# A change to a kernel

A Trainium2 kernel in raw Bass. Each change is traced through the code before it is run; then its result is given, and at the end why.

## The inputs

From the reference program:

~~~python
D_MODEL = 1024
BATCH = 1
SEQ = 512
DEPTH = 2
N_A_LAYERS = DEPTH // 2
N_B_LAYERS = DEPTH - N_A_LAYERS
SSM_EXPAND = 2
D_INNER = SSM_EXPAND * D_MODEL
SSM_HEAD_DIM = 64
SSM_HEADS = D_INNER // SSM_HEAD_DIM
SSM_GROUPS = 4
SSM_STATE = 128
CONV_WIDTH = 4
CHUNK = 256
CONV_DIM = D_INNER + 2 * SSM_GROUPS * SSM_STATE
SSM_IN_DIM = D_INNER + CONV_DIM + SSM_HEADS
MLA_HEADS = 16
QK_NOPE = 64
QK_ROPE = 32
V_HEAD = 64
Q_LORA = 384
KV_LORA = 256
ROPE_BASE = 10000.0
Q_BLOCK = 128
MLA_IN_DIM = Q_LORA + MLA_HEADS * V_HEAD
EPS = 1e-6
DEPTH_2 = 1
CHUNK_2 = 128
A_WIDTH = D_MODEL
A_HEADS = 8
A_HEAD_DIM = A_WIDTH // A_HEADS
B_WIDTH = D_MODEL
B_GROUPS = 16
B_GROUP_DIM = B_WIDTH // B_GROUPS
CONV_WIDTH_2 = 3
D_FF = ((8 * D_MODEL // 3 + 127) // 128) * 128
N_IN = 2 * A_WIDTH + 3 * B_WIDTH + 2 * D_MODEL
_drawn_inputs = setup_inputs
def setup_inputs(seed=0):
    out = dict(first_inputs(seed))
    for name, value in second_inputs(seed + 1).items():
        if name != "x":
            out[name + "_2"] = value
    return out
def setup_inputs(seed=0):
    import zlib
    import numpy as np
    out = dict(_drawn_inputs(seed))
    spreads = {}
    factors = {'g_pre': 3.906,
     'ssm_conv_b': 4.161,
     'ssm_g_out': 6.064,
     'kv_g_in': 8.0,
     'kv_g_latent': 8.0,
     'mla_g_q': 8.0,
     'g_final': 82.313,
     'sgu_norm_2': 100.375,
     'sgu_b_2': 92.041,
     'ffn2_norm_2': 20.116,
     'ssm_D': 2.926,
     'ffn1_norm_2': 8.0,
     'mix_norm_2': 3.879,
     'conv_w_2': 3.138,
     'w_proj_b_2': 3.172}
    for name, (base, spread) in spreads.items():
        noise = np.random.default_rng([zlib.crc32(name.encode()), seed]).standard_normal(out[name].shape)
        drawn = base * np.exp(spread * noise) if base else spread * noise
        out[name] = __import__('jax').numpy.asarray(drawn.astype(out[name].dtype))
    for name, factor in factors.items():
        out[name] = (out[name] * factor).astype(out[name].dtype)
    return out
~~~

## The kernel

This version passes the check below. Parts that the changes do not touch are left out, as marked.

~~~python
from collections import defaultdict
from contextlib import ExitStack
import numpy as np
import concourse.bass as bass
from concourse import mybir
F32 = mybir.dt.float32
F32R = mybir.dt.float32r
BF16 = mybir.dt.bfloat16
I32 = mybir.dt.int32
ACT = mybir.ActivationFunctionType
ALU = mybir.AluOpType
AX = mybir.AxisListType
D = 1024
S = 512
KT = D // 128
EPS = 1e-6
# ... lines 17 to 19 left out
AHEAD = NS - 1
N_CONST = 17
EARLY = [32, 36, 16, 17, 18, 0, 1, 19, 2]
BIG = -3.0e38
SCALE = 96 ** -0.5
MAGIC = 12582912.0
PI = float(np.float32(np.pi)) - 2e-7
OFF = [0, 512, 896, 1152]
# ... lines 28 to 33 stand in the diff
        ("sgu_norm", 8), ("conv_w2", 24), ("ffn2_norm", 8), ("final_norm", 8), ("dt_bias", 1), ("A_log", 1),
        ("inv", 1), ("sign", 1)]
def vec_columns():
    at, out = 0, {}
    for name, n in VECS:
        out[name] = (at, n)
        at += n
# ... lines 41 to 157 left out
    tile(19, [(5, ("spread", 1)), (7, ("tok", 0))])
# ... lines 159 to 190 left out
class Sem:
# ... lines 192 to 194 left out
    def next(self):
        self.n += 1
        return self.h, self.n
# ... lines 198 to 201 left out
    def up(self):
        self.n += 1
        return self.h
class Waits:
    def __init__(self, engine):
        self.engine = engine
        self.met = {}
    def wait_ge(self, sem, value):
        if self.met.get(sem.name, 0) < value:
            self.met[sem.name] = value
            self.engine.wait_ge(sem, value)
class Banks:
    def __init__(self):
        self.bank, self.full, self.empty, self.before, self.top = {}, {}, {}, {}, {}
    def place(self, key, bank, full, empty):
        self.bank[key], self.full[key], self.empty[key] = bank, full, empty
        self.before[key] = self.top.get(bank)
        self.top[bank] = key
class Ring:
    def __init__(self, ids):
        self.ids, self.at = ids, 0
    def next(self):
        b = self.ids[self.at % len(self.ids)]
        self.at += 1
        return b
class Squares:
# ... lines 228 to 230 left out
    def add(self, key):
# ... lines 232 to 244 left out
def build_in(nc, dr, out, top):
    def sem(name):
        return top.enter_context(nc.semaphore(name))
# ... lines 248 to 256 left out
    H = sb("H", [128, KT, S])
    SQ = [sb(f"SQ{i}", [128, S]) for i in range(2)]
    ACC = sb("ACC", [128, S])
    TB = sb("TB", [128, S])
    RS = sb("RS", [128, S])
    cols, nv = vec_columns()
    vec = sb("vec", [128, nv])
    ident = sb("ident", [128, 128])
    ones = sb("ones", [128, 128])
    identb = sb("identb", [128, 128], BF16)
    mneg = sb("mneg", [128, 128], BF16)
    SV, SS, RN, RQ, RT, RP, GV, GW, GN = [sb(n, [128, 4]) for n in ("SV", "SS", "RN", "RQ", "RT", "RP", "GV", "GW",
                                                                     "GN")]
    gain2 = sb("gain2", [128, KT])
    PB = [top.enter_context(nc.psum_tensor(f"pb{i}", [128, S], F32)) for i in range(8)]
# ... lines 272 to 280 left out
    before = low("before", [128, 128], F32, ph2)
# ... lines 282 to 343 left out
    def col(name, i=0):
        at = cols[name][0] + i
        return vec[:, at:at + 1]
    s_raw = [sem(f"s_raw{i}") for i in range(NR)]
    s_x = [sem(f"s_x{i}") for i in range(KT)]
    s_dw = sem("s_dw")
    s_vec, s_pos, s_bias, s_ws, s_out = sem("s_vec"), sem("s_pos"), sem("s_bias"), sem("s_ws"), sem("s_out")
    s_hi, s_lo, s_unit = sem("s_hi"), sem("s_lo"), sem("s_unit")
    s_xhi, s_xlo = sem("s_xhi"), sem("s_xlo")
    s_res = sem("s_res")
    s_sq, s_fold, s_sums, s_sv = sem("s_sq"), sem("s_fold"), sem("s_sums"), sem("s_sv")
    s_groot, s_root, s_spread, s_rs, s_vroot = [sem("s_" + n) for n in ("groot", "root", "spread", "rs", "vroot")]
    s_const, s_warm = sem("s_const"), sem("s_warm")
    s_xsq, s_xall = sem("s_xsq"), sem("s_xall")
    a_step, v_step, g_step = Chain(sem("s_act_step")), Chain(sem("s_dve_step")), Chain(sem("s_pool_step"))
    s_dww, s_dtraw, s_dtev, s_dtabs, s_dtexp, s_dt = [sem("s_dt" + n) for n in ("w", "raw", "ev", "abs", "exp", "")]
    s_nega, s_cum, s_prior, s_pv = sem("s_nega"), sem("s_cum"), sem("s_prior"), sem("s_pv")
    s_cm, s_hq, s_chh, s_chl = sem("s_cm"), sem("s_hq"), sem("s_chh"), sem("s_chl")
    s_flip, s_nct, s_cmt = sem("s_flip"), sem("s_nct"), sem("s_cmt")
    s_u, s_conv, s_silu = sem("s_u"), sem("s_conv"), sem("s_silu")
    s_mix, s_cb, s_tok, s_xd = sem("s_mix"), sem("s_cb"), sem("s_tok"), sem("s_xd")
    s_dec, s_ll, s_mul, s_y, s_yn = sem("s_dec"), sem("s_ll"), sem("s_mul"), sem("s_y"), sem("s_yn")
    s_zed, s_zsilu, s_zg, s_ynorm = sem("s_zed"), sem("s_zsilu"), sem("s_zg"), sem("s_ynorm")
    s_yhi, s_ylo = sem("s_yhi"), sem("s_ylo")
    s_rotarg, s_sin, s_rot = sem("s_rotarg"), sem("s_sin"), sem("s_rot")
    s_craw, s_kr, s_krope, s_ckhi, s_cklo = [sem("s_" + n) for n in ("craw", "kr", "krope", "ckhi", "cklo")]
    s_cqhi, s_cqlo = sem("s_cqhi"), sem("s_cqlo")
    s_rk, s_tq, s_sg, s_sgs, s_v, s_vt = sem("s_rk"), sem("s_tq"), sem("s_sg"), sem("s_sgs"), sem("s_v"), sem("s_vt")
    s_qp, s_qe, s_qt, s_kh = sem("s_qp"), sem("s_qe"), sem("s_qt"), sem("s_kh")
    s_sc, s_low, s_exp, s_tot = sem("s_sc"), sem("s_low"), sem("s_exp"), sem("s_tot")
    s_pwd, s_pwa, s_turn, s_pt = sem("s_pwd"), sem("s_pwa"), sem("s_turn"), sem("s_pt")
    s_val, s_ot, s_gain, s_mlo = sem("s_val"), sem("s_ot"), sem("s_gain"), sem("s_mlo")
    s_hn, s_ga, s_gs, s_up, s_hg, s_hhi, s_hlo = [sem("s_" + n) for n in ("hn", "ga", "gs", "up", "hg", "hhi", "hlo")]
    s_vg, s_vsq, s_vgn, s_ug, s_ugg = [sem("s_" + n) for n in ("vg", "vsq", "vgn", "ug", "ugg")]
# ... lines 378 to 383 stand in the diff
    POOL_LO = range(unit["qa", 0], unit["qb", 3] + 1)
    DVE_HI = range(unit["qa", 0], unit["mla_out", 1] + 1)
    steps, last_gates, tail = ssm_steps()
    convs = [x[1] for x in steps if x[0] == "conv"]
    conv_no = {n: i for i, n in enumerate(convs)}
    spreads = {n: i for i, n in enumerate(("x", "g0", "g1", "g2", "g3", "kv", "ck", "cq", "both", "first", "mix", "f2",
                                           "fin0", "fin1"))}
    sums_no = {n: i + 1 for i, n in enumerate(("x", "g0", "g1", "g2", "g3", "kv", "ck", "cq", "m1", "m2", "mx", "f2",
                                               "fin0", "fin1"))}
    rooted = {n: (s_root, i + 1) for i, n in enumerate(("x", "kv", "first", "both", "mx", "f2", "fin0", "fin1"))}
    rooted.update({n: (s_groot, i + 1) for i, n in enumerate(("g0", "g1", "g2", "g3", "ck", "cq"))})
    rooted["mix"] = rooted["mx"]
    root_of = {"both": RQ, "ck": RT, **{n: GN for n in ("g0", "g1", "g2", "g3", "cq")}}
    taken = {n: i + 1 for i, n in enumerate(("x", "g0", "g1", "g2", "g3", "kv", "ck", "cq", "m", "m2", "mx", "f2", "fin0",
# ... lines 398 to 402 left out
    sizes = {"g0": 4, "g1": 4, "g2": 4, "g3": 4, "kv": 8, "ck": 2, "cq": 3, "m1": 8, "m2": 8, "mx": 8, "f2": 8,
             "fin": 7}
# ... lines 405 to 415 left out
    bk = Banks()
    ring, tring, cring = Ring([4, 5, 0, 1, 7, 6, 0, 3, 0]), Ring([2, 3]), Ring([4, 5])
    for what, n, *more in steps:
        if what == "tile":
            if n == 2:
                tring = Ring([2, 7])
            if n == 33:
                ring = Ring([1, 0])
# ... lines 424 to 462 left out
    ring = Ring([0, 1, 2, 4])
# ... lines 464 to 468 left out
    ring = Ring([4, 5, 6, 0, 1])
# ... lines 470 to 497 left out
    ring = Ring([7, 1, 0])
    place_project(-1)
    ring = Ring([7, 1])
    for h in range(18):
        if h == 1:
            ring = Ring([0, 1])
# ... lines 504 to 521 left out
    ring = Ring([4, 5, 6, 1, 2])
    for n in range(3, 8):
        bk.place(("mo", n), ring.next(), whole("mla_out", n), (s_res, 8 + n + 1))
    def place_ffn(f):
        ring = Ring([0, 1, 2, 4, 5, 6, 7] if f == 0 else [1, 2, 4, 5, 6, 7, 0])
        name = f"ffn{f + 1}"
        for j in range(2 * FT):
            up, t = j % 2, j // 2
            bk.place((name, up, t), ring.next(), whole(name + "_in", FT * up + t),
                     (s_up if up else s_ga, FT * f + t + 1))
            if f == 0 and j == 1:
                bk.place("sum m", 3, (s_sums, sums_no["m2"]), (s_sv, taken["m2"]))
            if f == 0 and j == READY[0]:
                bk.place("spread both", 3, (s_spread, spreads["both"] + 1), (s_rs, 3))
            if f == 0 and j == READY[0] + 2:
                bk.place("spread first", 3, (s_spread, spreads["first"] + 1), (s_hn, 8))
            if f == 1 and j == 0:
                bk.place("sum f2", 3, (s_sums, sums_no["f2"]), (s_sv, taken["f2"]))
            if f == 1 and j == READY[1]:
                bk.place("spread f2", 3, (s_spread, spreads["f2"] + 1), (s_rs, 5))
        for c in range(KT if f == 0 else KT - 1):
            bk.place((name, 2, c), ring.next(), whole(name + "_out", 3 * c + 2), (s_res, 16 * (f + 1) + c + 1))
# ... lines 544 to 552 stand in the diff
            bk.place(("vg", hf, i), ((4, 5, 6, 7), (0, 1, 2, 4))[hf][i], whole("mix_v", 4 * hf + 3),
                     (s_vg, 4 * hf + i + 1))
        if hf == 0:
            bk.place("sum mx", 3, (s_sums, sums_no["mx"]), (s_sv, taken["mx"]))
        else:
            bk.place("spread mix", 3, (s_spread, spreads["mix"] + 1), (s_rs, 4))
    ring, mring = Ring([5, 6, 7]), Ring([0, 1, 2, 4])
    for j in range(10):
        if j < 8:
            bk.place(("ug", j), ring.next(), whole("mix_in", j), (s_ug, j + 1))
        if j >= 2:
            bk.place(("mt", j - 2), mring.next(), (s_mt, j - 1), (s_g1, j - 1))
    ring = Ring([0, 1, 2, 4, 5, 6, 7])
    for j in range(8):
        bk.place(("c1", j), ring.next(), whole("mix_in", 16 + j), (s_c1, j + 1))
        bk.place(("mid", j), ring.next(), whole("mix_in", 24 + j), (s_mid, j + 1))
        bk.place(("cw", j), ring.next(), whole("mix_in", 8 + j), (s_cwx, j + 1))
    for j in range(8):
        for p in range(2):
            bk.place(("e", j, p), ring.next(), whole("mix_in", 32 + 8 * p + j), (s_e, 2 * j + p + 1))
            bk.place(("proj", j, p), ring.next(), whole(("proj_a", "proj_b")[p], j), (s_proj, 2 * j + p + 1))
# ... lines 574 to 584 left out
    def _(e):
        w = Waits(e)
        e.dma_start(H[:, 0, :], dr["x"][0]).then_inc(s_x[0], 16)
        for j in range(len(seq)):
# ... lines 589 to 592 left out
            if j == 0:
                for t in range(1, KT):
                    e.dma_start(H[:, t, :], dr["x"][t]).then_inc(s_x[t], 16)
            if j == unit["ffn1_out", 23] + AHEAD + NR:
                w.wait_ge(*whole("ffn1_out", 23))
                w.wait_ge(s_xlo, tile_x(5, 7))
                w.wait_ge(s_sq, sq.square["mx", 7])
                e.dma_start(BB[:, :], dr["sgu_b"]).then_inc(s_bias, 16)
# ... lines 601 to 610 stand in the diff
        w = Waits(e)
        n_unit = [0]
        def take(name, n):
            j = unit[name, n]
            assert j == n_unit[0]
            n_unit[0] += 1
            w.wait_ge(s_lo, j + 1)
            return wr[j % NS], wl[j % NS]
        def opened(key):
            old = bk.before[key]
            if old is not None:
                w.wait_ge(*bk.empty[old])
            return PB[bk.bank[key]]
# ... lines 624 to 627 left out
        def sums(key, at=0, bank=None):
            b = "sum " + (key if bank is None else bank)
            o = opened(b) if at == 0 else PB[bk.bank[b]]
# ... lines 631 to 639 left out
        def spread(key):
# ... lines 641 to 645 left out
            m.then_inc(s_spread, 1)
# ... lines 647 to 657 left out
        def ssm_side(what, *m):
# ... lines 659 to 667 left out
            elif what == "flip":
# ... lines 669 to 672 left out
                e.transpose(o[:, 128:256], CM[:, :], ident[:, :]).then_inc(s_flip, 1)
# ... lines 674 to 751 left out
        def latents():
# ... lines 753 to 777 left out
            for hf in range(2):
                for i in range(4):
# ... lines 780 to 782 left out
                    tk = slice(128 * i, 128 * i + 128)
# ... lines 784 to 824 left out
        def turn_most(h):
            w.wait_ge(s_pwd, h + 1)
            w.wait_ge(s_pwa, h + 1)
            turn(opened(("pt", h, 0)), h, 0, 0).then_inc(s_turn, 1)
# ... lines 829 to 831 left out
        def turn_rest(h):
            turn(opened(("pt", h, 2)), h, 2, 0).then_inc(s_turn, 1)
# ... lines 834 to 885 left out
        def ffn(f):
            name = f"ffn{f + 1}"
            def side(j):
# ... lines 889 to 891 left out
                if f == 0 and j == READY[0]:
                    spread("both")
                if f == 0 and j == READY[0] + 2:
                    spread("first")
                if f == 1 and j == 0:
                    sums("f2")
                if f == 1 and j == READY[1]:
                    spread("f2")
# ... lines 900 to 902 left out
            for c in range(KT if f == 0 else KT - 1):
                o = opened((name, 2, c))
                for n in range(3):
                    r, l = take(name + "_out", 3 * c + n)
                    for k in range(8 if n < 2 else 6):
                        t = 8 * n + k
                        w.wait_ge(s_hlo, FT * f + t + 1)
# ... lines 910 to 923 stand in the diff
            w.wait_ge(*rooted[f"fin{p}"])
# ... lines 925 to 938 stand in the diff
                        parts.append(take("ffn2_out", 21 + t // 8))
                    r, l = parts[t // 8]
                    w.wait_ge(s_hlo, FT + t + 1)
                    s = slice(128 * (t % 8), 128 * (t % 8) + 128)
                    m = three(o[:, tk], r[:, s], l[:, s], HRS[1][:, t, tk], HLS[1][:, t, tk], t == 0, t == FT - 1)
                m.then_inc(s_last, 1)
            last_sums(1)
            last_spread(1)
        def second_mixer():
            for hf in range(2):
                for k in range(4):
                    r, l = take("mix_v", 4 * hf + k)
                    for t in (2 * k, 2 * k + 1):
                        c = slice(512 * (t % 2), 512 * (t % 2) + 512)
                        if t == 6 and hf == 0:
                            sums("mx")
                        if t == 6 and hf == 1:
                            spread("mix")
                        w.wait_ge(s_xlo, tile_x(5, t))
                        for i in range(4):
                            o = opened(("vg", hf, i)) if t == 0 else PB[bk.bank["vg", hf, i]]
                            tk = slice(128 * i, 128 * i + 128)
# ... lines 961 to 998 left out
    def _(e):
# ... lines 1000 to 1002 left out
        def hi():
# ... lines 1004 to 1011 left out
            e.activation(wr[j % NS][:, 0:width(j)], raw[j % NR][:, 0:width(j)], ACT.Copy).then_inc(s_hi, 1)
        def square(key, src, gain=1.0):
            i = sq.slot.get(key)
            if i is None:
                e.activation(accs[key[0]][:, :], src, ACT.Square, scale=gain).then_inc(s_sq, 1)
# ... lines 1017 to 1019 left out
            e.activation(SQ[i][:, :], src, ACT.Square, scale=gain).then_inc(s_sq, 1)
        def x_hi(t, src, gain):
            if gain is None:
                e.activation(XR[:, t, :], src, ACT.Copy).then_inc(s_xhi, 1)
            else:
                e.activation(XR[:, t, :], src, ACT.Copy, scale=gain).then_inc(s_xhi, 1)
# ... lines 1026 to 1038 left out
        def side(what, *m):
            if what == "prior":
                w.wait_ge(s_cm, 1)
                e.activation(HQ[:, :], CM[:, :], ACT.Copy).then_inc(s_hq, 1)
# ... lines 1043 to 1046 left out
            elif what == "flip":
                w.wait_ge(*bk.full["flip"])
                e.activation(CMT[:, :, :].rearrange("p a b -> p (a b)"), PB[3][:, 128:256], ACT.Copy).then_inc(c.up(), 1)
# ... lines 1050 to 1052 left out
                e.activation(DTT[:, :, :].rearrange("p a b -> p (a b)"), PB[3][:, 0:128], ACT.Copy).then_inc(s_nct, 1)
        def decays(q):
            for h in (2 * q, 2 * q + 1):
                v = LL[q % 2][:, h % 2, :]
                o = PB[bk.bank["decay", h]]
                w.wait_ge(*bk.full["decay", h])
# ... lines 1059 to 1071 left out
                e.activation(diag, diag, ACT.Exp, scale=-1.0).then_inc(s_ll, 1)
        def y_hi(t):
            w.wait_ge(s_ynorm, t + 1)
            e.activation(YR[:, t, :], YN[:, t, :], ACT.Copy).then_inc(s_yhi, 1)
        def after_residual(stage, n, session, st, gain):
            w.wait_ge(s_res, 8 * stage + n + 1)
# ... lines 1078 to 1080 left out
        def first_mixer():
            done = False
            for what, n, *more in steps:
# ... lines 1084 to 1091 left out
                elif what == "dt" and n == 1:
                    w.wait_ge(s_dtabs, 1)
                    e.activation(T1[:, :], T1[:, :], ACT.Exp, scale=-1.0).then_inc(s_dtexp, 1)
# ... lines 1095 to 1131 left out
        def latents():
# ... lines 1133 to 1143 left out
            for i, n in enumerate(MLA_ORDER):
                hi()
                if i == 0:
                    for t in range(2):
                        w.wait_ge(s_craw, t + 1)
                        w.wait_ge(s_rot, 1)
                        e.activation(CK[:, 0, t, :], craw[t], ACT.Copy, scale=col("kv_g_latent", t)).then_inc(s_ckhi, 1)
                        square(("ck", t), craw[t])
                if n < 3:
                    w.wait_ge(s_craw, 3 + n)
                    e.activation(CQ[:, 0, n, :], craw[2 + n], ACT.Copy, scale=col("g_q", n)).then_inc(s_cqhi, 1)
# ... lines 1155 to 1159 left out
            for hf in range(2):
                hi()
                for i in range(4):
                    w.wait_ge(*bk.full["v", hf, i])
                    w.wait_ge(s_groot, 5)
                    e.activation(VT[:, i, 512 * hf:512 * hf + 512], PB[bk.bank["v", hf, i]][:, :], ACT.Copy,
                                 scale=RT[:, i:i + 1]).then_inc(s_vt, 1)
        def turned(h, piece, b, c0, c1):
# ... lines 1168 to 1170 left out
            e.activation(PT[h % 2][:, c0:c1], PB[b][:, 0:c1 - c0], ACT.Copy).then_inc(s_pt, 1)
        def attention():
            hi()
            hi()
            for h in range(18):
# ... lines 1176 to 1186 left out
                if h < 16:
# ... lines 1188 to 1191 left out
                    for i, b, at in ((3, 2, 0), (2, 3, 0), (0, 3, 384), (1, 4, 0)):
                        n = 128 * (i + 1)
                        e.activation(pp[:, POFF[i]:POFF[i] + n], PB[b][:, at:at + n], ACT.Exp, bias=sm[:, 1, i:i + 1],
                                     scale=SCALE, accum_out=sm[:, 2, i:i + 1]).then_inc(s_exp, 1)
# ... lines 1196 to 1202 left out
            for n in range(6):
                hi()
                w.wait_ge(s_res, 8 + n + 1)
# ... lines 1206 to 1208 left out
            w.wait_ge(s_res, 15)
# ... lines 1210 to 1212 left out
            w.wait_ge(s_res, 16)
# ... lines 1214 to 1218 left out
        def ffn(f, gain):
            for j in range(2 * FT):
                hi()
                for i in ffn_turn(f, j):
# ... lines 1223 to 1226 left out
                    else:
                        w.wait_ge(s_hg, FT * f + t + 1)
                        e.activation(HRS[f][:, t, :], UPS[f][t % 2][:, :], ACT.Copy).then_inc(s_hhi, 1)
# ... lines 1230 to 1234 left out
        def second_mixer():
            for hf in range(2):
                for k in range(4 + hf):
                    hi()
                for i in range(4):
                    part = VG[:, i, 512 * hf:512 * hf + 512]
                    w.wait_ge(*bk.full["vg", hf, i])
                    w.wait_ge(*rooted["mx"])
                    e.activation(part, PB[bk.bank["vg", hf, i]][:, :], ACT.Gelu_apprx_tanh,
                                 scale=RN[:, i:i + 1]).then_inc(s_vg, 1)
                    w.wait_ge(s_vg, 4 * hf + i + 1)
                    e.activation(SQ[i % 2][:, :], part, ACT.Square, accum_out=vs[:, i, hf:hf + 1]).then_inc(s_vsq, 1)
            for j in range(10):
                if 1 <= j < 8:
                    hi()
                if j >= 2:
                    i = (j - 2) % 3
                    w.wait_ge(s_gu, j - 1)
                    e.activation(YA[:, 0, j - 2, :], G1[i][:, :], ACT.Copy).then_inc(s_yahi, 1)
# ... lines 1254 to 1256 left out
            for j in range(8):
# ... lines 1258 to 1260 left out
                e.activation(YB[:, 0, j, :], CW[j % 2][:, :], ACT.Copy).then_inc(s_ybhi, 1)
            for j in range(8):
# ... lines 1263 to 1269 left out
                e.activation(MG[:, 0, j, :], CW[j % 2][:, :], ACT.Copy).then_inc(s_mghi, 1)
# ... lines 1271 to 1276 left out
        e.activation(RQ[:, :], RQ[:, :], ACT.Square)
        w.wait_ge(s_vec, 16)
        for t in range(KT):
            w.wait_ge(s_x[t], 16)
            x_hi(t, H[:, t, :], col("g_pre0", t))
            if t == 0:
                hi()
        for t in range(KT):
            if t == 2:
                hi()
            e.activation(xsq[t], H[:, t, :], ACT.Square).then_inc(s_xsq, 1)
        hi()
        e.activation(negA[:, :], col("A_log"), ACT.Exp).then_inc(c.up(), 1)
        first_mixer()
        latents()
        attention()
# ... lines 1293 to 1305 stand in the diff
        c = v_step
        n_lo = [0]
        def lo():
            j = n_lo[0]
            n_lo[0] += 1
            if j >= len(seq):
                return
            if j in DVE_HI:
# ... lines 1314 to 1323 left out
        def fold(*key):
# ... lines 1325 to 1329 left out
            e.tensor_tensor(acc[:, :], acc[:, :], SQ[i][:, :], ALU.add).then_inc(s_fold, 1)
# ... lines 1331 to 1340 left out
        def newton(dst, done, k=slice(0, 4)):
            e.tensor_scalar(dst[:, k].bitcast(I32), SV[:, k].bitcast(I32), -0.5, float(0x5F3759DF), ALU.mult,
                            ALU.add).then_inc(c.up(), 1)
            for i in range(3):
                w.wait_ge(c.h, c.n)
                e.scalar_tensor_tensor(out=SS[:, k], in0=dst[:, k], scalar=1.0, in1=dst[:, k], op0=ALU.mult,
                                       op1=ALU.mult).then_inc(c.up(), 1)
                w.wait_ge(c.h, c.n)
                e.scalar_tensor_tensor(out=SS[:, k], in0=SS[:, k], scalar=-0.5, in1=SV[:, k], op0=ALU.mult,
                                       op1=ALU.mult).then_inc(c.up(), 1)
                w.wait_ge(c.h, c.n)
                m = e.scalar_tensor_tensor(out=dst[:, k], in0=SS[:, k], scalar=1.5, in1=dst[:, k], op0=ALU.add,
                                           op1=ALU.mult)
                m.then_inc(done if i == 2 and done is not None else c.up(), 1)
        def root(key, n=D):
            w.wait_ge(*bk.full["sum " + key])
            e.tensor_scalar(SV[:, :], PB[3][:, 0:4], 1.0 / n, EPS, ALU.mult, ALU.add).then_inc(s_sv, 1)
            w.wait_ge(s_sv, taken[key])
            newton(RN, s_root)
        def row_scale(key):
            b = bk.bank["spread " + key]
            w.wait_ge(*bk.full["spread " + key])
            e.tensor_copy(RS[:, :], PB[b][:, :]).then_inc(s_rs, 1)
        def sum_of(key, n):
            w.wait_ge(*bk.full["sum " + key])
            if key != "g0":
                w.wait_ge(s_groot, rooted[key][1] - 1)
            e.tensor_scalar(GV[:, :], PB[bk.bank["sum " + key]][:, 0:4], 1.0 / n, EPS, ALU.mult, ALU.add).then_inc(s_sv, 1)
        def softplus():
            b = PB[bk.bank["dt"]]
            w.wait_ge(*bk.full["dt"])
# ... lines 1372 to 1377 left out
            e.tensor_scalar(DT[:, :], DT[:, :], col("dt_bias"), None, ALU.add).then_inc(c.up(), 1)
# ... lines 1379 to 1381 left out
        def softplus_end():
            w.wait_ge(s_dtexp, 1)
            e.tensor_scalar(T2[:, :], T1[:, :], 2.0, None, ALU.add).then_inc(c.up(), 1)
            w.wait_ge(c.h, c.n)
            e.reciprocal(T3[:, :], T2[:, :]).then_inc(c.up(), 1)
# ... lines 1387 to 1401 left out
            e.scalar_tensor_tensor(out=DT[:, :], in0=T3[:, :], scalar=2.0, in1=DT[:, :], op0=ALU.mult,
                                   op1=ALU.add).then_inc(s_dt, 1)
# ... lines 1404 to 1407 left out
            e.tensor_tensor_scan(CM[:, :], T2[:, :], T1[:, :], 0.0, ALU.mult, ALU.add).then_inc(s_cum, 1)
# ... lines 1409 to 1416 left out
        def side(what, *m):
# ... lines 1418 to 1421 left out
            elif what == "prior":
                w.wait_ge(*bk.full["prior"])
                e.tensor_copy(prior[:, :], PB[3][:, 0:1]).then_inc(s_pv, 1)
                w.wait_ge(s_pv, 1)
                e.tensor_scalar(CM[:, :], CM[:, :], prior[:, 0:1], None, ALU.add).then_inc(s_cm, 1)
# ... lines 1427 to 1433 left out
            elif what == "mix":
                g, k = m
                n = S - 128 * k
                w.wait_ge(*bk.full["mix", g, k])
                e.tensor_tensor(CB[g % 2][:, OFF[k]:OFF[k] + n], PB[bk.bank["mix", g, k]][:, 0:n], tri[:, 0:n],
                                ALU.mult).then_inc(s_cb, 1)
            elif what == "tok":
                t = m[0]
                j, h = t % 4, 2 * t
                w.wait_ge(*bk.full["tok", t])
# ... lines 1444 to 1446 left out
                e.tensor_tensor(XD[:, :, j, :].rearrange("p s (a d) -> p s a d", a=2),
                                PB[bk.bank["tok", t]][:, :].rearrange("p (s a d) -> p s a d", s=4, a=2),
                                DTT[:, :, h:h + 2].unsqueeze(3).to_broadcast([128, 4, 2, 64]), ALU.mult).then_inc(s_xd, 1)
# ... lines 1450 to 1453 left out
            elif what == "gscale":
                key = f"spread g{m[0]}"
                w.wait_ge(*bk.full[key])
                for t in range(4 * m[0], 4 * m[0] + 4):
                    e.scalar_tensor_tensor(out=YN[:, t, :], in0=YN[:, t, :], scalar=col("g_out", t),
                                           in1=PB[bk.bank[key]][:, :], op0=ALU.mult, op1=ALU.mult).then_inc(s_ynorm, 1)
        def evict(n):
            w.wait_ge(*bk.full["p", n])
# ... lines 1462 to 1464 left out
        def conv(n):
# ... lines 1466 to 1472 left out
            e.tensor_scalar(cv, u[:, 0:S], col("conv_w", 4 * ch), col("conv_b", ch), ALU.mult, ALU.add).then_inc(c.up(), 1)
# ... lines 1474 to 1747 left out
        def ffn_side(f, j):
# ... lines 1749 to 1751 left out
            if f == 0 and j == 1:
# ... lines 1753 to 1765 left out
                e.tensor_tensor(RQ[:, :], RQ[:, :], RN[:, :], ALU.mult).then_inc(s_root, 1)
            if f == 0 and j == READY[0]:
                row_scale("both")
            if f == 0 and READY[0] + 2 <= j < READY[0] + 6:
                w.wait_ge(*bk.full["spread first"])
# ... lines 1771 to 1778 left out
        def ffn(f, gain):
            name = f"ffn{f + 1}"
            for j in range(2 * FT):
                lo()
                ffn_side(f, j)
                for i in ffn_turn(f, j):
# ... lines 1785 to 1787 left out
                    w.wait_ge(*bk.full[name, up, t])
                    w.wait_ge(s_rs, 3 if f == 0 else 5)
                    if not up:
                        e.tensor_tensor(ga, o[:, :], RS[:, :], ALU.mult).then_inc(s_ga, 1)
                        continue
                    e.tensor_tensor(hu, o[:, :], RS[:, :], ALU.mult).then_inc(s_up, 1)
# ... lines 1794 to 1805 left out
        def second_mixer():
# ... lines 1807 to 1817 left out
            e.tensor_tensor(vr[:, :], vs[:, :, 0], vs[:, :, 1], ALU.add).then_inc(c.up(), 1)
            w.wait_ge(c.h, c.n)
            e.tensor_scalar(SV[:, :], vr[:, :], 1.0 / D, EPS, ALU.mult, ALU.add).then_inc(c.up(), 1)
# ... lines 1821 to 1826 left out
            for j in range(10):
                if 1 <= j < 8:
                    lo()
                if j >= 2:
# ... lines 1831 to 1833 left out
                    w.wait_ge(*bk.full["mt", k])
                    w.wait_ge(s_bias, 16)
                    e.scalar_tensor_tensor(out=g1[:, :].rearrange("p (c q) -> p c q", c=4),
                                           in0=o[:, :].rearrange("p (c q) -> p c q", c=4), scalar=col("sgu_norm", k),
                                           in1=BB[:, 128 * k:128 * k + 128].unsqueeze(1).to_broadcast([128, 4, 128]),
                                           op0=ALU.mult, op1=ALU.add).then_inc(s_g1, 1)
# ... lines 1840 to 1844 left out
                if j < 8:
                    w.wait_ge(*bk.full["ug", j])
                    w.wait_ge(s_rs, 4)
                    e.tensor_tensor(UG[:, j, :], PB[bk.bank["ug", j]][:, :], RS[:, :], ALU.mult).then_inc(s_ug, 1)
# ... lines 1849 to 1853 left out
            for j in range(8):
# ... lines 1855 to 1857 left out
                w.wait_ge(*bk.full["c1", j])
                e.tensor_tensor(C1[:, :], PB[bk.bank["c1", j]][:, :], RS[:, :], ALU.mult).then_inc(s_c1, 1)
                lo()
                w.wait_ge(s_c1, j + 1)
                w.wait_ge(*bk.full["mid", j])
                e.tensor_tensor(mid, PB[bk.bank["mid", j]][:, :], C1[:, :], ALU.mult).then_inc(s_mid, 1)
                w.wait_ge(s_mid, j + 1)
                e.tensor_tensor(mid, mid, RS[:, :], ALU.mult).then_inc(c.up(), 1)
                w.wait_ge(c.h, c.n)
                e.tensor_scalar(cw, TP[i][:, 0:S], col("conv_w2", 3 * j), None, ALU.mult).then_inc(c.up(), 1)
                for k in (1, 2):
                    w.wait_ge(c.h, c.n)
                    e.scalar_tensor_tensor(out=cw, in0=TP[i][:, k:k + S], scalar=col("conv_w2", 3 * j + k), in1=cw,
                                           op0=ALU.mult, op1=ALU.add).then_inc(c.up(), 1)
                lo()
                w.wait_ge(c.h, c.n)
                e.tensor_tensor(cw, cw, RS[:, :], ALU.mult).then_inc(c.up(), 1)
                w.wait_ge(c.h, c.n)
                w.wait_ge(*bk.full["cw", j])
                e.tensor_tensor(cw, cw, PB[bk.bank["cw", j]][:, :], ALU.mult).then_inc(s_cwx, 1)
                w.wait_ge(s_ybhi, j + 1)
                e.tensor_tensor(YB[:, 1, j, :], cw, YB[:, 0, j, :].bitcast(F32), ALU.subtract).then_inc(s_yblo, 1)
            for j in range(8):
                for p in range(2):
# ... lines 1882 to 1884 left out
                    w.wait_ge(*bk.full["e", j, p])
                    e.tensor_tensor(x, PB[bk.bank["e", j, p]][:, :], RS[:, :], ALU.mult).then_inc(s_e, 1)
                    lo()
                    w.wait_ge(*bk.full["proj", j, p])
                    w.wait_ge(s_es, i)
                    e.tensor_tensor(x, x, PB[bk.bank["proj", j, p]][:, :], ALU.mult).then_inc(s_proj, 1)
                m = CW[j % 2][:, :]
                w.wait_ge(s_proj, 2 * j + 2)
                e.tensor_tensor(m, m, TP[j % 2][:, 0:S], ALU.add).then_inc(s_mg, 1)
# ... lines 1894 to 1909 left out
        e.tensor_tensor(DW[:, :, :], DW[:, :, :], vec[:, g:g + KT].unsqueeze(2).to_broadcast([128, KT, 32]),
                        ALU.mult).then_inc(s_dww, 1)
        lo()
        for t in range(1, KT):
# ... lines 1914 to 1916 left out
            e.tensor_tensor(ACC[:, :], ACC[:, :], xsq[t], ALU.add).then_inc(s_xall if t == KT - 1 else c.up(), 1)
# ... lines 1918 to 1922 left out
        attention()
        ffn(0, "mix_norm")
        second_mixer()
        ffn(1, None)
        fold("fin", 6)
        def last_residual(p):
            tk = slice(256 * p, 256 * p + 256)
# ... lines 1930 to 1954 stand in the diff
        c = g_step
        e.memset(ident[:, :], 0.0).then_inc(s_const, 1)
        e.memset(ones[:, :], 1.0).then_inc(s_const, 1)
        w.wait_ge(s_const, 2)
        e.affine_select(out=ident[:, :], in_=ident[:, :], compare_op=ALU.not_equal, fill=1.0, base=0,
                        pattern=[[-1, 128]], channel_multiplier=1).then_inc(s_const, 1)
        e.memset(tri[:, :], 1.0).then_inc(s_const, 1)
# ... lines 1962 to 1971 left out
        for i, d in enumerate((32, 64, 96)):
# ... lines 1973 to 1986 left out
        for key, dst in (("g0", GN), ("g1", GN), ("g2", GN), ("g3", GN), ("ck", RT), ("cq", GN)):
            w.wait_ge(s_sv, taken[key])
            if key in ("g1", "g2", "g3"):
                w.wait_ge(s_spread, spreads[key])
            e.tensor_scalar(dst[:, :].bitcast(I32), GV[:, :].bitcast(I32), -0.5, float(0x5F3759DF), ALU.mult,
                            ALU.add).then_inc(c.up(), 1)
            for i in range(3):
                w.wait_ge(c.h, c.n)
                e.tensor_tensor(GW[:, :], dst[:, :], dst[:, :], ALU.mult).then_inc(c.up(), 1)
                mul(GW, GW, GV)
                w.wait_ge(c.h, c.n)
                e.tensor_scalar(GW[:, :], GW[:, :], -0.5, 1.5, ALU.mult, ALU.add).then_inc(c.up(), 1)
                w.wait_ge(c.h, c.n)
                e.tensor_tensor(dst[:, :], dst[:, :], GW[:, :], ALU.mult).then_inc(s_groot if i == 2 else c.up(), 1)
        for j in POOL_LO:
            w.wait_ge(s_lo, j)
# ... lines 2003 to 2008 stand in the diff
    return np.ascontiguousarray(w.transpose(2, 1, 0, 3)).reshape(w.shape[2], 128, k * 128)
def rows_of(w, width):
    k = w.shape[0] // 256
    w = w.reshape(k, 2, 128, w.shape[1] // width, width)
    return np.ascontiguousarray(w.transpose(3, 0, 2, 1, 4)).reshape(-1, 128, 2 * width)
def lay_out(inputs):
    z = {n: np.asarray(a) for n, a in inputs.items()}
# ... lines 2016 to 2027 left out
    up = z["kv_w_up"].reshape(256, 16, 128)
# ... lines 2029 to 2096 left out
~~~

## The check

Each version is built for the chip and then run in the instruction-level simulator with its race detector on. The run must end, and the outputs must be finite and agree with the reference within bounds. A version can fail by a data race, a semaphore race, a deadlock, NaN or inf, wrong values, a read of memory that it has not written, or a refusal by the build. The simulator fills memory that was never written with NaN and refuses most reads of bytes that still belong to an earlier tile.

## Change 1, to the kernel above

~~~diff
--- before.py
+++ after.py
@@ -28,6 +28,7 @@
 POFF = [0, 128, 384, 768]
 TOFF = [0, 512, 1024, 896]
 READY = [3, 1]
+POOL_OUT = [0, 1]
 MLA_ORDER = [3, 4, 5, 6, 0, 1, 2, 7, 8, 9, 10]
 VECS = [("g_pre0", 8), ("g_pre1", 8), ("conv_w", 96), ("conv_b", 24), ("ssm_D", 16), ("g_out", 16),
         ("kv_g_in", 8), ("kv_g_latent", 2), ("g_q", 3), ("g_final", 8), ("ffn1_norm", 8), ("mix_norm", 8),
@@ -378,6 +379,9 @@
     s_mt, s_g1, s_gu, s_yahi, s_yalo = [sem("s_" + n) for n in ("mt", "g1", "gu", "yahi", "yalo")]
     s_c1, s_mid, s_cwx, s_ybhi, s_yblo = [sem("s_" + n) for n in ("c1", "mid", "cwx", "ybhi", "yblo")]
     s_e, s_es, s_proj, s_mg, s_mghi, s_mglo = [sem("s_" + n) for n in ("e", "es", "proj", "mg", "mghi", "mglo")]
+    s_lastroot = sem("s_lastroot")
+    s_presum, s_prescale, s_row, s_lastrow = sem("s_presum"), sem("s_prescale"), sem("s_row"), sem("s_lastrow")
+    s_poolfin = sem("s_poolfin")
     s_last, s_lastsq, s_fin = sem("s_last"), sem("s_lastsq"), sem("s_fin")
     seq = unit_order()
     unit = {name: i for i, name in enumerate(seq)}
@@ -544,9 +548,11 @@
         if f == 1:
             for p in range(2):
                 bk.place(("last", p), ring.next(), (s_last, p + 1), (s_res, 40 + p))
+                if p == 1:
+                    bk.place("row", ring.next(), (s_row, 1), (s_lastrow, 1))
                 b = 3 if p == 0 else ring.next()
                 bk.place(("sum", p), b, (s_sums, sums_no[f"fin{p}"]), (s_sv, taken[f"fin{p}"]))
-                bk.place(("spread", p), b, (s_spread, spreads[f"fin{p}"] + 1), (s_fin, 8 * p + 8))
+                bk.place(("spread", p), b, (s_spread, spreads[f"fin{p}"] + 1), (s_fin, KT))
     place_ffn(0)
     for hf in range(2):
         for i in range(4):
@@ -601,10 +607,12 @@
                 e.dma_start(WS[:, :, :], dr["sgu_w"]).then_inc(s_ws, 16)
         for p in range(2):
             tk = slice(256 * p, 256 * p + 256)
-            for n in range(KT):
-                if p == 0 or n % 2 == 0:
-                    w.wait_ge(s_fin, 8 * p + n + 1)
-                    e.dma_start(out[n][:, tk], H[:, n, tk]).then_inc(s_out, 16)
+            for n in range(KT) if p == 0 else range(2, KT, 2):
+                w.wait_ge(s_fin, n + 1 if p == 0 else KT + n - len(POOL_OUT) + 1)
+                e.dma_start(out[n][:, tk], H[:, n, tk]).then_inc(s_out, 16)
+                if p == 1 and n == 4:
+                    w.wait_ge(s_poolfin, 1)
+                    e.dma_start(out[POOL_OUT[0]][:, tk], H[:, POOL_OUT[0], tk]).then_inc(s_out, 16)
         w.wait_ge(s_out, 32 * KT)
     @block.tensor
     def _(e):
@@ -910,14 +918,17 @@
                         s = slice(128 * k, 128 * k + 128)
                         m = three(o[:, :], r[:, s], l[:, s], HRS[f][:, t, :], HLS[f][:, t, :], t == 0, t == FT - 1)
                     m.then_inc(s_unit, 1)
-        def last_sums(p):
+        def early_sums(p):
             o = opened(("sum", p))
             w.wait_ge(s_fold, sq.folded["fin", 6])
+            for i in (2 * p, 2 * p + 1):
+                m = e.matmul(o[:, 4 + i:5 + i], ACC[:, 128 * i:128 * i + 128], ones[:, 0:1], start=True, stop=True)
+            m.then_inc(s_presum, 1)
+        def last_sums(p):
+            o = PB[bk.bank["sum", p]]
             w.wait_ge(s_lastsq, p + 1)
             for i in (2 * p, 2 * p + 1):
-                tk = slice(128 * i, 128 * i + 128)
-                e.matmul(o[:, i:i + 1], ACC[:, tk], ones[:, 0:1], start=True, stop=False)
-                m = e.matmul(o[:, i:i + 1], TB[:, tk], ones[:, 0:1], start=False, stop=True)
+                m = e.matmul(o[:, i:i + 1], TB[:, 128 * i:128 * i + 128], ones[:, 0:1], start=True, stop=True)
             m.then_inc(s_sums, 1)
         def last_spread(p):
             o = opened(("spread", p))
@@ -925,14 +936,23 @@
             for i in (2 * p, 2 * p + 1):
                 m = e.transpose(o[:, 128 * i:128 * i + 128], RN[:, i:i + 1].to_broadcast([128, 128]), ident[:, :])
             m.then_inc(s_spread, 1)
+            if p == 1:
+                o = opened("row")
+                for i in (2, 3):
+                    m = e.transpose(o[:, 128 * i:128 * i + 128], RN[:, i:i + 1].to_broadcast([128, 128]), ident[:, :])
+                m.then_inc(s_row, 1)
         def last_tile():
             parts = []
             for p in range(2):
                 o = opened(("last", p))
                 tk = slice(256 * p, 256 * p + 256)
                 for t in range(FT):
+                    if p == 0 and t == 17:
+                        early_sums(0)
                     if p == 1 and t == 7:
                         last_sums(0)
+                    if p == 1 and t == 19:
+                        early_sums(1)
                     if p == 1 and t == 17:
                         last_spread(0)
                     if p == 0 and t % 8 == 0:
@@ -1293,13 +1313,24 @@
         ffn(0, "mix_norm")
         second_mixer()
         ffn(1, None)
-        for p in range(2):
-            tk = slice(256 * p, 256 * p + 256)
-            w.wait_ge(s_res, 40 + p)
-            e.activation(TB[:, tk], H[:, 7, tk], ACT.Square).then_inc(s_lastsq, 1)
-        for n in range(1, KT, 2):
-            w.wait_ge(s_fin, 8 + n + 1)
-            e.dma_start(out[n][:, 256:512], H[:, n, 256:512]).then_inc(s_out, 16)
+        def last_root(p):
+            k = slice(2 * p, 2 * p + 2)
+            w.wait_ge(s_sv, taken[f"fin{p}"])
+            e.activation(SS[:, k], SV[:, k], ACT.Sqrt).then_inc(s_lastroot, 1)
+        last_root(0)
+        tk = slice(256, 512)
+        for n in POOL_OUT:
+            w.wait_ge(s_fin, n + 1)
+            e.activation(H[:, n, tk], H[:, n, tk], ACT.Copy, scale=col("final_norm", n)).then_inc(s_prescale, 1)
+        last_root(1)
+        w.wait_ge(s_row, 1)
+        e.activation(RS[:, tk], PB[bk.bank["row"]][:, tk], ACT.Copy).then_inc(s_lastrow, 1)
+        for n in range(3, KT, 2):
+            if n == KT - 1:
+                w.wait_ge(s_poolfin, 2)
+                e.dma_start(out[POOL_OUT[1]][:, tk], H[:, POOL_OUT[1], tk]).then_inc(s_out, 16)
+            w.wait_ge(s_fin, KT + n - len(POOL_OUT) + 1)
+            e.dma_start(out[n][:, tk], H[:, n, tk]).then_inc(s_out, 16)
     @block.vector
     def _(e):
         w = Waits(e)
@@ -1930,25 +1961,45 @@
             w.wait_ge(*bk.full["last", p])
             e.scalar_tensor_tensor(out=H[:, 7, tk], in0=PB[bk.bank["last", p]][:, tk], scalar=0.5, in1=H[:, 7, tk],
                                    op0=ALU.mult, op1=ALU.add).then_inc(s_res, 1)
+            w.wait_ge(s_res, 40 + p)
+            e.tensor_tensor(TB[:, tk], H[:, 7, tk], H[:, 7, tk], ALU.mult).then_inc(s_lastsq, 1)
+        def early_sum(p):
+            k = slice(2 * p, 2 * p + 2)
+            w.wait_ge(s_presum, p + 1)
+            e.tensor_scalar(RT[:, k], PB[bk.bank["sum", p]][:, 4 + 2 * p:6 + 2 * p], 1.0 / D, EPS, ALU.mult,
+                            ALU.add).then_inc(c.up(), 1)
+            w.wait_ge(c.h, c.n)
         def last_root(p):
             k = slice(2 * p, 2 * p + 2)
             w.wait_ge(*bk.full["sum", p])
-            e.tensor_scalar(SV[:, k], PB[bk.bank["sum", p]][:, k], 1.0 / D, EPS, ALU.mult, ALU.add).then_inc(s_sv, 1)
-            w.wait_ge(s_sv, taken[f"fin{p}"])
-            newton(RN, s_root, k)
+            e.scalar_tensor_tensor(out=SV[:, k], in0=PB[bk.bank["sum", p]][:, k], scalar=1.0 / D, in1=RT[:, k],
+                                   op0=ALU.mult, op1=ALU.add).then_inc(s_sv, 1)
+            w.wait_ge(s_lastroot, p + 1)
+            e.reciprocal(RN[:, k], SS[:, k]).then_inc(c.up(), 1)
+            w.wait_ge(c.h, c.n)
+            e.scalar_tensor_tensor(out=SS[:, k], in0=RN[:, k], scalar=1.0, in1=RN[:, k], op0=ALU.mult,
+                                   op1=ALU.mult).then_inc(c.up(), 1)
+            w.wait_ge(c.h, c.n)
+            e.scalar_tensor_tensor(out=SS[:, k], in0=SS[:, k], scalar=-0.5, in1=SV[:, k], op0=ALU.mult,
+                                   op1=ALU.mult).then_inc(c.up(), 1)
+            w.wait_ge(c.h, c.n)
+            e.scalar_tensor_tensor(out=RN[:, k], in0=SS[:, k], scalar=1.5, in1=RN[:, k], op0=ALU.add,
+                                   op1=ALU.mult).then_inc(s_root, 1)
         def last_scale(p, tiles):
             tk = slice(256 * p, 256 * p + 256)
             w.wait_ge(*bk.full["spread", p])
             for n in tiles:
                 e.scalar_tensor_tensor(out=H[:, n, tk], in0=H[:, n, tk], scalar=col("final_norm", n),
                                        in1=PB[bk.bank["spread", p]][:, tk], op0=ALU.mult, op1=ALU.mult).then_inc(s_fin, 1)
+        early_sum(0)
         last_residual(0)
         last_root(0)
-        last_scale(0, range(5))
+        last_scale(0, range(4))
+        early_sum(1)
         last_residual(1)
-        last_scale(0, range(5, KT))
+        last_scale(0, range(4, KT))
         last_root(1)
-        last_scale(1, range(KT))
+        last_scale(1, range(len(POOL_OUT), KT))
     @block.gpsimd
     def _(e):
         w = Waits(e)
@@ -2003,6 +2054,10 @@
             w.wait_ge(s_hi, j + 1)
             e.tensor_tensor(wl[j % NS][:, 0:width(j)], raw[j % NR][:, 0:width(j)],
                             wr[j % NS][:, 0:width(j)].bitcast(F32), ALU.subtract).then_inc(s_lo, 1)
+        w.wait_ge(s_prescale, len(POOL_OUT))
+        w.wait_ge(s_lastrow, 1)
+        for i, n in enumerate(POOL_OUT):
+            e.tensor_tensor(H[:, n, 256:512], H[:, n, 256:512], RS[:, 256:512], ALU.mult).then_inc(s_poolfin, 1)
 def lhs_tiles(w, cols):
     k = w.shape[0] // 128
     w = w[:, cols].reshape(k, 128, -1, 128)
~~~

### Trace

1. Hunks in order.
   - `POOL_OUT = [0, 1]` is a new module constant.
   - Six new semaphores: `s_lastroot`, `s_presum`, `s_prescale`, `s_row`, `s_lastrow`, `s_poolfin`.
   - Placement: new key `"row"` from the ring for p=1; the empties of `("spread", p)` become `(s_fin, KT)`.
   - Sync queue: the p=1 stores become n=2,4,6 plus tile 0.
   - PE: `early_sums` writes columns 4+i; `last_sums` is reduced to TB only; `last_spread(1)` also writes `"row"`; there are calls at t=17 (p=0) and t=19 (p=1).
   - ACT: the squares are removed; Sqrt into SS, in-place scaling of H tiles 0 and 1, a copy into RS, and stores n=3,5,7 plus tile 1 are added.
   - DVE: squares into TB, `early_sum` into RT, a new `last_root`, and changed scale ranges.
   - Pool: two multiplies of H by RS.

2. Semaphore total. The printed declarations come to about 134 plus `NR`; six more stay below the 256 on the core that the Trainium skill's overview gives, of which some are reserved. No SBUF or PSUM tensor is added, so space is unchanged.

3. Banks. FT is 2816/128 = 22. For f=1 the ring `[1, 2, 4, 5, 6, 7, 0]` is advanced 44 times for the up/gate tiles and 7 times for c=0..6, 51 in all, and 51 mod 7 = 2. So `("last", 0)` gets bank 4, `("last", 1)` bank 5, `"row"` bank 6, and sum/spread 1 bank 7. Sum/spread 0 stay in bank 3. The predecessors are c=1 in bank 5 (position 45), c=2 in bank 6 (46) and c=3 in bank 7 (47). Their empties are s_res 34, 35 and 36, reached by DVE before fold 6. Does anything open after spread 0 and rely on the altered empty? Bank 3 gets no later key, nor does bank 7 after spread 1, so `(s_fin, KT)` is never waited on.

4. `early_sums(0)` at p=0, t=17: `opened(("sum", 0))` waits for `"spread f2"`'s empty, (s_rs, 5), so DVE's read of bank 3 is over. It waits for `sq.folded["fin", 6]`, so ACC is final. It writes columns 4 and 5, then s_presum=1. Can the fold depend on PE work after t=17? `fold("fin", 6)` precedes all of DVE's last-tile code and needs only tile 6's residual and square, whose PE work comes before `last_tile`. No cycle. The weight units it needs are made inside earlier loops; even the old code had DVE wait for `("last", 0)` at this place.

5. DVE `early_sum(0)`: waits s_presum 1, reads `[:, 4:6]`, writes `RT[:, 0:2]`, and waits on its own chain. `last_sums(0)` then writes columns 0 and 1 of the same bank at p=1, t=7. Can PE collide with the read of columns 4:6? PE waits s_lastsq 1, which DVE raises only after that read was waited for. The PSUM page warns that bank × quadrant is the unit; the semaphore covers it. `start=True` clears bits, not data, and columns 4:6 have already been consumed. For p=1 the write is to columns 6 and 7 and the read is `4 + 2p : 6 + 2p` = 6:8. They agree.

6. Old contents of RT. Among them was the `ck` root, written by Pool and read by PE and by ACT in the `VT` evictions. Those reads precede attention, whose results DVE has consumed. The printed users end there, so for them the reuse is ordered.

7. TB moves from ACT to DVE. `last_residual(p)` raises s_res to 40+p, waits for it, then writes `TB[:, tk]` and raises s_lastsq to p+1. PE waits for p+1 and reads the same token half. The p=1 write is to columns 256:512, disjoint from PE's first read. An earlier PE read of TB for a sum is covered, since `root` waits on `bk.full["sum ..."]`. Was the removed ACT wait ordering anything else? ACT now reads SV only after s_sv and H only after s_fin, so the remaining accesses have their own waits.

8. The root. DVE writes `SV[:, k] = sum/D + RT`, where RT holds the presum/D + EPS; EPS enters once. s_sv reaches `taken["fin0"]`. ACT waits for that, writes `SS[:, k] = sqrt(SV)`, and sets s_lastroot=1. DVE waits p+1, takes the reciprocal into RN, squares into SS, multiplies by -0.5·SV, then RN·(1.5 + SS). That is one Newton step for v^-1/2, each op separated by a chain wait. Does the reading of SV by DVE need its own wait? s_lastroot follows ACT's wait on s_sv, which covers it. The ScalarE page warns that sqrt is loose, but 58 ULP measured followed by a Newton step is harmless. Operands: PSUM as in0 and SBUF as in1, one PSUM input only. Legal.

9. RN and PE. For p=1 DVE writes RN columns 2:4; PE's spread 0 reads columns 0:2 and was waited for by `last_scale(0, ...)`. `last_spread(0)` at p=1, t=17 opens with s_sv fin0 and s_root fin0, then overwrites bank 3 columns 0:256. DVE's reads of sum 0 are behind s_sv. Closed.

10. Deadlock walk. PE: t=7 needs s_lastsq 1 (DVE after s_last 1, set at the end of p=0). t=17 needs s_root fin0 (DVE, with ACT's Sqrt). t=19 is `early_sums(1)`, needing only s_res 36 and the fold. DVE: early 0, residual 0, root 0, scale tiles 0..3 after PE's t=17, early 1 after t=19, residual 1 after s_last 2. PE then does `last_sums(1)` on s_lastsq 2. DVE scales tiles 4..7 and waits for the sum. ACT between roots waits for s_fin 1 and 2, both inside the first scale call, so `last_root(1)` on ACT is reachable. PE finishes spread 1, then row. Pool waits on s_prescale 2 and s_lastrow 1. No cycle.

11. Bank 7 for p=1: `early_sums(1)` writes columns 6 and 7, DVE reads them before raising s_lastsq 2, then `last_sums(1)` writes columns 2 and 3. `last_spread(1)` waits s_sv fin1 and writes 256:512. ACT reads bank 6 after s_row while DVE reads bank 7 after s_spread. Does the second pair of transposes collide with DVE? They go to bank 6, not 7, so no shared bank.

12. ACT's in-place `H[:, n, 256:512]` for n=0,1. Other users of those bytes: DVE's `last_scale(1, range(2, 8))` skips them, and `last_scale(0)` touches columns 0:256 only. The p=0 stores read 0:256 only. Earlier residual writes and squares are behind s_fin ≥ 1. The wait for tile 0 is s_fin 1, tile 1 is s_fin 2. Copy with a per-partition scale is already used in `x_hi`.

13. RS. Its last printed readers are the DVE products in `ffn(1)`, long before s_row. ACT writes columns 256:512 from bank 6 columns 256:512, exactly those transposed for i=2,3. Pool reads the same slice after s_lastrow 1. Pool operands H and RS are both SBUF, so the PSUM ban on GpSimd is kept. The value is x·g·r for tiles 0 and 1, matching DVE's formula for the others.

14. Counts at the stores. s_fin: tiles 0..7 for p=0 give 1..8; p=1 tile n gives 8 + (n-2) + 1 = n+7. Sync waits `KT + n - 2 + 1` = 9, 11, 13 for n=2,4,6; ACT waits 10, 12, 14 for n=3,5,7, and 14 is the total raised. Could s_poolfin 1 be met by tile 1 instead of tile 0? Both increments belong to Pool instructions issued tile 0 first; the GPSIMD page says an instruction completes only when all eight cores are done, and each core works its share in sequence, so tile 1 cannot complete first. The pair also touches different bytes.

15. Output total: sync 8 + 3 + 1 = 12, ACT 3 + 1 = 4, sixteen stores × 16 = 256 = `32 * KT`. Tile 0 second half goes out after n=4, tile 1 before n=7. Every half is stored once, and the final wait is reachable.

16. Weighing. No fault was met. The riskiest new access is PE's sharing of one bank between `early_sums` and `last_sums` with DVE reading in between; `w.wait_ge(s_lastsq, p + 1)` on PE, raised after DVE's waited `early_sum`, closes it. The left-out earlier uses of TB and RT and the set of activation tables carry the remaining doubt. The forecast is a pass.

Verdict before the run: it passes the check (chance of passing: 88 in 100).

### Result

The version passed the check. It also gave the right result on a Trainium2 chip.

## Why change 1 passed

A near version failed with a data race:

~~~text
PsumBankConflict: PSUM bank conflict (core 0): Activation READ(pb6) and the earlier DVE READ(pb6) both use PSUM bank 6, partitions 0-31, and nothing orders them: the earlier instruction is DVE instruction #1502 and engine Activation is only synchronized with DVE instructions through #1496.
[cut]
~~~

From that version to this one (the hunks that bear on the fault; 2 others are left out):

~~~diff
--- before.py
+++ after.py
@@ -381,5 +381,6 @@
     s_e, s_es, s_proj, s_mg, s_mghi, s_mglo = [sem("s_" + n) for n in ("e", "es", "proj", "mg", "mghi", "mglo")]
     s_lastroot = sem("s_lastroot")
-    s_presum, s_prescale, s_lastrow, s_poolfin = sem("s_presum"), sem("s_prescale"), sem("s_lastrow"), sem("s_poolfin")
+    s_presum, s_prescale, s_row, s_lastrow = sem("s_presum"), sem("s_prescale"), sem("s_row"), sem("s_lastrow")
+    s_poolfin = sem("s_poolfin")
     s_last, s_lastsq, s_fin = sem("s_last"), sem("s_lastsq"), sem("s_fin")
     seq = unit_order()
@@ -548,4 +549,6 @@
             for p in range(2):
                 bk.place(("last", p), ring.next(), (s_last, p + 1), (s_res, 40 + p))
+                if p == 1:
+                    bk.place("row", ring.next(), (s_row, 1), (s_lastrow, 1))
                 b = 3 if p == 0 else ring.next()
                 bk.place(("sum", p), b, (s_sums, sums_no[f"fin{p}"]), (s_sv, taken[f"fin{p}"]))
@@ -931,4 +937,9 @@
                 m = e.transpose(o[:, 128 * i:128 * i + 128], RN[:, i:i + 1].to_broadcast([128, 128]), ident[:, :])
             m.then_inc(s_spread, 1)
+            if p == 1:
+                o = opened("row")
+                for i in (2, 3):
+                    m = e.transpose(o[:, 128 * i:128 * i + 128], RN[:, i:i + 1].to_broadcast([128, 128]), ident[:, :])
+                m.then_inc(s_row, 1)
         def last_tile():
             parts = []
@@ -1313,7 +1324,10 @@
             e.activation(H[:, n, tk], H[:, n, tk], ACT.Copy, scale=col("final_norm", n)).then_inc(s_prescale, 1)
         last_root(1)
-        w.wait_ge(*bk.full["spread", 1])
-        e.activation(RS[:, tk], PB[bk.bank["spread", 1]][:, tk], ACT.Copy).then_inc(s_lastrow, 1)
+        w.wait_ge(s_row, 1)
+        e.activation(RS[:, tk], PB[bk.bank["row"]][:, tk], ACT.Copy).then_inc(s_lastrow, 1)
         for n in range(3, KT, 2):
+            if n == KT - 1:
+                w.wait_ge(s_poolfin, 2)
+                e.dma_start(out[POOL_OUT[1]][:, tk], H[:, POOL_OUT[1], tk]).then_inc(s_out, 16)
             w.wait_ge(s_fin, KT + n - len(POOL_OUT) + 1)
             e.dma_start(out[n][:, tk], H[:, n, tk]).then_inc(s_out, 16)
~~~

The easiest place to break is the second-half row scale at the end. DVE reads `PB[bk.bank["spread", p]]` in `last_scale(1, ...)` while ACT copies the same row scale into `RS` for Pool. Both reads become ready after PE's transposes, and nothing orders them.

In the near version ACT waited on `bk.full["spread", 1]` and read that same bank. Its ring gives `("last", 0)` bank 4, `("last", 1)` bank 5 and the spread bank 6. That matches the message's Activation READ(pb6) against DVE READ(pb6). The DVE instruction is likely one of the `last_scale(1, ...)` multiplies, since the message gives only #1502.

This version places `"row"` in bank 6, which moves sum and spread 1 to bank 7. PE transposes RN a second time into `opened("row")` and raises `s_row`. ACT waits `w.wait_ge(s_row, 1)` and reads only that bank, while DVE reads bank 7.

The deciding rule is in the message and in the Trainium skill's PSUM page: two engines on one bank and quadrant at once collide, reads against reads included. Before the change, the printed tail had only DVE reading the spread.

The trace in hindsight. The forecast was right. Step 11 decided it: ACT reads bank 6 after `s_row` while DVE reads bank 7 after `s_spread`. Step 3 gave the banks, and its arithmetic recounts (51 mod 7 = 2), agreeing with pb6 in the near version once `"row"` is removed. Step 16 ranked the `early_sums` and `last_sums` sharing as riskiest, whereas the near version broke on the spread read that step 11 had closed. Steps 6, 7 and 13 rested partly on left-out uses of RT, TB and RS; the pass settles those for the checker, and the chip run gave the right result. Step 4 leaned on left-out lines for the fold.

To carry over. When a change lets a second engine read a PSUM tile that another engine also reads, check that a semaphore orders the two reads or that each reads its own bank, because two unordered reads of one bank and quadrant collide.
